# A change to a kernel

A Trainium2 kernel in raw Bass. Each change is traced through the code before it is run; then its result is given, and at the end why.

## The inputs

From the reference program:

~~~python
D_MODEL = 1024
BATCH = 1
SEQ = 512
DEPTH = 2
GRID_W = 64
CTX_LEN = 256
HEAD_DIM = 64
N_HEADS_A = 8
N_KV_A = 2
N_HEADS_B = 8
N_KV_B = 2
BRANCH_WIDTH = 512
CONV_K = 3
WINDOW = 128
Q_BLOCK = 128
N_BRANCH = 3
N_EXPERTS = 16
EXPERT_HIDDEN = 1024
CAPACITY_FACTOR = 2
ROPE_BASE = 10000.0
EPS = 1e-6
NEG_INF = -1e30
KV_A = N_KV_A * HEAD_DIM
KV_B = N_KV_B * HEAD_DIM
KV_END = 2 * KV_A + 2 * KV_B
OFF_QA = KV_END
OFF_QB = OFF_QA + N_HEADS_A * HEAD_DIM
OFF_CONV = OFF_QB + N_HEADS_B * HEAD_DIM
OFF_GATE = OFF_CONV + 3 * BRANCH_WIDTH
PROJ_WIDTH = OFF_GATE + N_BRANCH * D_MODEL
DEPTH_2 = 1
A_HEAD_DIM = 64
A_HEADS_PER_GROUP = 4
A_GROUPS = ((128, 1), (512, 4), (2048, 16))
A_HEADS = A_HEADS_PER_GROUP * len(A_GROUPS)
A_WIDTH = A_HEADS * A_HEAD_DIM
A_OUT = A_HEADS_PER_GROUP * A_HEAD_DIM
A_ROT_DIM = A_HEAD_DIM // 4
A_ROPE_THETA = 500000.0
B_HEADS = 8
B_NOPE = 64
B_ROPE = 32
B_QK = B_NOPE + B_ROPE
B_V = 64
B_Q_RANK = 512
B_KV_RANK = 256
B_ROPE_THETA = 10000.0
def setup_inputs(seed=0):
    out = dict(first_inputs(seed))
    for name, value in second_inputs(seed + 1).items():
        if name != "x":
            out[name + "_2"] = value
    return out
def setup_inputs(seed=0):
    import zlib
    import numpy as np
    out = dict(_drawn_inputs(seed))
    spreads = {}
    factors = {'g_mix': 3.532,
     'g_ffn': 4.627,
     'qg_a': 8.0,
     'kg_a': 8.0,
     'qg_b': 8.0,
     'kg_b': 8.0,
     'sink_b': 8.0,
     'b_gate_2': 64.0,
     'mla_q_norm_2': 22.68,
     'norm_mix_pre_2': 6.072,
     'mla_kv_norm_2': 8.0,
     'w_o_a_2': 3.127,
     'norm_mix_post_2': 8.0,
     'norm_mlp_pre_2': 8.0,
     'norm_mlp_post_2': 21.702}
    for name, (base, spread) in spreads.items():
        noise = np.random.default_rng([zlib.crc32(name.encode()), seed]).standard_normal(out[name].shape)
        drawn = base * np.exp(spread * noise) if base else spread * noise
        out[name] = __import__('jax').numpy.asarray(drawn.astype(out[name].dtype))
    for name, factor in factors.items():
        out[name] = (out[name] * factor).astype(out[name].dtype)
    return out
~~~

## The kernel

This version passes the check below. Parts that the changes do not touch are left out, as marked.

~~~python
from contextlib import ExitStack
import numpy as np
import concourse.bass as bass
from concourse import mybir
F32 = mybir.dt.float32
BF16 = mybir.dt.bfloat16
F32R = mybir.dt.float32r
U32 = mybir.dt.uint32
ALU = mybir.AluOpType
ACT = mybir.ActivationFunctionType
AX = mybir.AxisListType.X
D = 1024
NX = 512
NC_ = 256
T0 = NX + NC_
KD = 8
NE = 16
# ... lines 18 to 58 left out
    at, off = {}, 0
    for n, a in parts.items():
        at[n] = (off, a.shape[1])
# ... lines 62 to 71 left out
    def up(self, stage, *name):
        self.n += 1
        assert self.settled or (stage, name) not in self.value
        self.value[stage, name] = self.n
        return self.sem, 1
    def at(self, stage, *name):
        return self.sem, self.value[stage, name] if self.settled else 1
class Banks:
    def __init__(self, tiles):
        self.tiles, self.of, self.held = tiles, {}, {}
# ... lines 82 to 84 left out
    def take(self, key, *freed):
        tile, when = self.queue.pop(0)
        self.queue.append((tile, freed))
        self.of[key] = tile
        return tile, when
    def hold(self, key, *freed):
        tile, when = self.queue.pop(0)
        self.held[key] = (tile, freed)
        self.of[key] = tile
# ... lines 94 to 97 left out
    def then_inc(self, sem, by):
        return self
    def wait_ge(self, sem, value):
        return self
    def matmul(self, *a, **k):
        return self
# ... lines 104 to 109 left out
    def wait_ge(self, sem, value):
        if self.counts.get(id(sem), 0) < value:
            self.counts[id(sem)] = value
            self.e.wait_ge(sem, value)
# ... lines 114 to 129 left out
        self.tensor_copy, self.tensor_reduce, self.reciprocal = e.tensor_copy, e.tensor_reduce, e.reciprocal
# ... lines 131 to 135 left out
        self.pieces, self.units, self.n, self.unit, self.plain, self.heads = [], [], 0, {}, {}, set()
    def split(self, name, cols, *pieces):
        first, size = self.n, 0
        for srcs, many in pieces:
# ... lines 140 to 142 left out
        self.unit[name] = len(self.units)
# ... lines 144 to 152 left out
        self.first = first or range(len(aps))
    def add(self, srcs, many, kind, what):
        s = self.first[self.n] if self.n < len(self.aps) else (self.n - len(self.aps)) % self.turn
        self.n += 1
        self.count[s] += 16 * len(srcs)
        return s, srcs, many, kind, what, (self.sems[s], self.count[s])
# ... lines 159 to 172 left out
def build(nc, I, cst, cmask, crope, at, out):
    ctx = ExitStack()
    with ctx:
        def sb(name, cols, dt=F32):
            return ctx.enter_context(nc.sbuf_tensor(name, [128, cols], dt))
        def sem(name):
            return ctx.enter_context(nc.semaphore(name))
# ... lines 180 to 185 left out
        tmp = sb("tmp", 5632)
# ... lines 187 to 195 left out
        eps = sb("eps", 1)
        wr = sb("wr", 256)
        sm = sb("sm", 64)
# ... lines 199 to 201 left out
        whole = ctx.enter_context(nc.psum_tensor("ps", [128, 4096], F32))
        bank = Banks([whole[:, 1024 * i:1024 * i + 1024] for i in range(4)])
# ... lines 204 to 206 left out
        s_c, s_m, s_x, s_r, s_out, s_rows, s_sk, s_cr = (
            sem(n) for n in ("s_c", "s_m", "s_x", "s_r", "s_out", "s_rows", "s_sk", "s_cr"))
# ... lines 209 to 222 left out
        p_pt, p_xt, p_mod, p_modt, dn, p_bo, p_n, a_hd, a_sc, a_tr, a_pv, p_br, p_rt, p_xs, e_in, e_tr, e_dn, e_cb, p_out = signals(
            "p_pt", "p_xt", "p_mod", "p_modt", "dn", "p_bo", "p_n", "a_hd", "a_sc", "a_tr", "a_pv", "p_br", "p_rt", "p_xs",
            "e_in", "e_tr", "e_dn", "e_cb", "p_out")
        c_st, c_mod, hi, c_xh, c_ev, c_sq, c_ln, c_ex, n_sq, n_ln, n_rs, a_ex, a_pt, a_rb, g_sg, r_act, c_xs, e_si, e_y, c_out = signals(
            "c_st", "c_mod", "hi", "c_xh", "c_ev", "c_sq", "c_ln", "c_ex", "n_sq", "n_ln", "n_rs", "a_ex", "a_pt", "a_rb", "g_sg",
            "r_act", "c_xs", "e_si", "e_y", "c_out")
        d_st, d_mod, d_md, lo, d_y, d_xl, d_sw, d_z, d_s, d_o, d_cv, a_rm, a_ng, a_su, a_rc, a_tl, a_ov, d_wg, d_xo, r_dve, e_hb, e_ht, e_st, d_lz, d_ff, d_an, d_out = signals(
            "d_st", "d_mod", "d_md", "lo", "d_y", "d_xl", "d_sw", "d_z", "d_s", "d_o", "d_cv", "a_rm", "a_ng", "a_su", "a_rc", "a_tl", "a_ov",
            "d_wg", "d_xo", "r_dve", "e_hb", "e_ht", "e_st", "d_lz", "d_ff", "d_an", "d_out")
        l_rc, l_na, l_ma, l_an = signals("l_rc", "l_na", "l_ma", "l_an")
# ... lines 233 to 250 left out
        def expert_memory(l):
            m = Mem()
            m.stack = ctx.enter_context(ExitStack())
            if l:
                m.hbuf = AR(10240, 2048)
                m.stack.enter_context(nc.sbuf_tensor("early1", [128, EARLY[1] * SLOT], F32))
                m.taken = m.stack.enter_context(nc.sbuf_tensor("taken1", [128, 4096], F32))[:, :].rearrange("p (b d) -> p b d", b=4)
                return m
            m.hbuf = m.stack.enter_context(nc.sbuf_tensor(f"hbuf{l}", [128, 1536], F32))
            m.GC = m.stack.enter_context(nc.sbuf_tensor("gc", [128, 2048], F32R))[:, :].rearrange("p (g t) -> p g t", g=8)
            m.yc = m.stack.enter_context(nc.sbuf_tensor("yc", [128, 2048], F32R))[:, :]
            m.stack.enter_context(nc.sbuf_tensor("apart", [128, 512], F32))
# ... lines 263 to 265 left out
        MD, ME, MO = [None] * 3, [None] * 2, [None] * 2
# ... lines 267 to 270 left out
        with nc.sbuf_tensor("ada", [128, 12288], F32) as ada:
# ... lines 272 to 321 left out
        GX = gx[:, :].rearrange("p (g t) -> p g t", g=8)
        YX = [[[y[:, 1024 * j:1024 * j + 1024] for j in (0, 1)] for y in ys] for ys in ((y0, y1), (y2, y3))]
        LISTS = [[AR(R2 + 768 * i, 768) for i in range(4)], [AR(10240 + 512 * i, 512) for i in range(4)]]
        affT = aff[:, 0:96].rearrange("p (t e) -> p t e", t=6)
        TAKE, PICK = aff[:, 96:112].bitcast(U32), aff[:, 112:144]
# ... lines 327 to 399 left out
        def expert_loads(l):
            found = []
            def add(name, src, *freed):
                srcs = [(lambda b: b, src.rearrange("(p k) n -> p (k n)", k=2)) if l else
                        (lambda b: b.rearrange("p (k n) -> p k n", k=2), src.rearrange("(k p) n -> p k n", p=128))]
                if l and len(found) == STRIPS:
                    srcs = [(lambda b: b, src.rearrange("(p k) (q n) -> p (k q) n", k=2, q=4))]
                found.append((name, ES[l].add(srcs, SLOT, "plain", freed)))
# ... lines 408 to 411 left out
            def down(p):
                for f2 in range(4):
                    for x in (0, 1):
                        add(("dn", p, f2, x), I["w_e_down"][l][2 * p + x][256 * f2:256 * f2 + 256, :], e_dn, f"e{l}", p, f2)
# ... lines 416 to 448 left out
        WX = [mixer_weights(0), mixer_weights(1), None]
        EL = [expert_loads(0), None]
        for i, of in enumerate(ES[1].sems):
# ... lines 452 to 454 left out
        WX[2] = second_weights()
# ... lines 456 to 459 left out
        def halves_of(X, u):
            first, last, cols, size = X.units[u]
# ... lines 462 to 464 left out
        def split_pieces(X, u):
            first, last = X.units[u][:2]
# ... lines 467 to 476 left out
        def act_high(e, X, u, only=None):
            if u >= len(X.units):
                return
            m = MD[int(X.key[1])]
            for q, (s, srcs, many, kind, what, arrived) in split_pieces(X, u)[slice(None) if only is None else slice(only, only + 1)]:
                e.wait_ge(*arrived)
                if q > 1:
                    e.wait_ge(*multiplied(X, q - 2))
                o = 1024 * (q % 2)
                e.activation(in_heads(X, u, m.WH[:, o:o + many]), heads_of(X, u, halves.aps[s], many), ACT.Copy).then_inc(*hi.up(X.key, q))
        def dve_low(e, X, u, only=None):
# ... lines 488 to 495 left out
        def sp_dense(e, X, before, between={}):
# ... lines 497 to 505 left out
        def pe_linear3(e, X, name, M, T, key, *freed, low=None):
            u = X.unit[name]
            m = MD[int(X.key[1])]
            wh, wl = halves_of(X, u)
# ... lines 510 to 520 left out
        def pe_values3(e, X, name, chunks, low, key, *freed, behind=None):
            u = X.unit[name]
            m = MD[int(X.key[1])]
            wh, wl = halves_of(X, u)
            bufs = []
# ... lines 526 to 530 left out
            first = X.units[u][0]
# ... lines 532 to 555 left out
        def pe_aside(e, X, name, what, M, kn, o, last, key, *freed):
            u = X.unit[name]
            m = MD[int(X.key[1])]
            wh, wl = halves_of(X, u)
# ... lines 560 to 615 left out
        def dve_gain(e, pair, many=2):
# ... lines 617 to 660 left out
        def dve_fold(e, pair):
# ... lines 662 to 667 left out
            e.tensor_tensor(o, ps, b.unsqueeze(3).broadcast_to([128, 4, 4, many]), ALU.add).then_inc(*d_mod.up("mod", pair, 1))
            if n2 != 1:
                dve_gain(e, pair, many)
        def act_square(e, stage, k, src, T, bufs, total=None, seen=lambda t: t):
            if total is None:
                if k > 1:
                    e.wait_ge(*p_n.at(stage, k - 2))
                dst = bufs[k % 2]
            elif k == 0:
                dst = total
            else:
                if k > 2:
                    e.wait_ge(*l_na.at(stage, k - 2))
                dst = bufs[(k - 1) % 2]
            e.activation(seen(dst[:, 0:T]), src, ACT.Square).then_inc(*n_sq.up(stage, k))
        def pool_square(e, stage, k, T, bufs, total):
# ... lines 684 to 694 stand in the diff
            def add(src, first=False, last=False):
# ... lines 696 to 708 stand in the diff
                e.wait_ge(*w)
        def pe_square(e, stage, k, kn, T, sq):
            ps = bank.of["norm", stage]
            e.wait_ge(*n_sq.at(stage, k))
            for a, b in segs(T):
                i = e.matmul(ps[:, a:b], ones[:, :], sq[:, a:b], start=k == 0, stop=k == kn - 1)
            i.then_inc(*p_n.up(stage, k))
        def pe_total(e, stage, kn, T, total, last):
            pe_norm_take(e, stage)
            ps = bank.of["norm", stage]
            e.wait_ge(*l_na.at(stage, kn - 2))
            for a, b in segs(T):
                e.matmul(ps[:, a:b], ones[:, :], total[:, a:b], start=True, stop=False)
            e.wait_ge(*n_sq.at(stage, kn - 1))
            for a, b in segs(T):
                i = e.matmul(ps[:, a:b], ones[:, :], last[:, a:b], start=False, stop=True)
            i.then_inc(*p_n.up(stage, kn - 1))
        def act_rstd(e, stage, kn, T, n):
            r = rst[:, 0:T]
            e.wait_ge(*p_n.at(stage, kn - 1))
            e.activation(r, bank.of["norm", stage][:, 0:T], ACT.Ln, bias=eps[:, 0:1], scale=1.0 / n).then_inc(*n_ln.up(stage))
            e.wait_ge(*n_ln.at(stage))
            e.activation(r, r, ACT.Exp, scale=-0.5).then_inc(*n_rs.up(stage))
# ... lines 732 to 746 left out
        SUMS = sm[:, 32:38]
        VALUE = lambda h: KD // len(PARTS) * h
        def act_start(e):
# ... lines 750 to 757 left out
            for c in range(6):
# ... lines 759 to 761 left out
                e.activation(tmp[:, 2304 * (c % 2):2304 * (c % 2) + 1024], xload[:, c, :], ACT.Square,
                             accum_out=SUMS[:, c:c + 1]).then_inc(*n_sq.up("n0", c))
# ... lines 764 to 788 left out
            e.tensor_copy(PT[:, 0:128], bank.of["bias"][:, 0:128]).then_inc(*d_st.up("st", "bias"))
# ... lines 790 to 808 left out
            e.tensor_scalar(less[:, :], sink[:, :], -1.0, None, ALU.mult).then_inc(*d_st.up("st", "less"))
            e.wait_ge(s_m, 16)
            e.tensor_copy(MB[:, :], AR(R2, NMASK)).then_inc(*d_st.up("st", "mask"))
# ... lines 812 to 856 left out
        def act_split_mod(e, l, k):
            m, X = MD[l], WX[l]
            for w, (a, b) in enumerate(segs(T0)):
                e.wait_ge(*d_y.at(X.key, k, w))
                e.activation(m.XH[:, k, a:b], raw2[k % 2][:, a:b], ACT.Identity,
                             bias=mcol(l, 0, k, w)).then_inc(*c_xh.up(X.key, "mod", k, w))
# ... lines 863 to 910 left out
        def dve_rope(e, stage, n, T, M, sin, dst, lo_, normed, swap=SWAP16):
# ... lines 912 to 1060 left out
                e.tensor_scalar(ng, mx, -s["scale"], None, ALU.mult).then_inc(*a_ng.up(A.stage, i))
# ... lines 1062 to 1064 left out
                e.scalar_tensor_tensor(out=f(ng), in0=f(mx), scalar=-s["scale"], in1=less, op0=ALU.mult, op1=ALU.min).then_inc(*a_ng.up(A.stage, i))
                e.wait_ge(*a_ng.at(A.stage, i))
                e.tensor_tensor(f(A.small(i, 3)), f(ng), sk, ALU.add).then_inc(*a_ng.up(A.stage, i, "sink"))
        def act_soft(e, A, i):
# ... lines 1069 to 1072 left out
            src, dst = A.units(i, A.scores(i)), A.units(i, A.P[i % 3])
            for u in range(s["U"]):
                e.activation(dst[:, u], src[:, u], ACT.Exp, bias=A.small(i, 1)[:, u:u + 1], scale=s["scale"],
                             accum_out=A.small(i, 2)[:, u:u + 1]).then_inc(*a_ex.up(A.stage, i, u))
# ... lines 1077 to 1095 left out
        def load_sides(A, i, n):
            blocks, dst, shape = A.steps[i][0]["loads"][n]
            ps = turned.of[A.stage, i, n][:, 0:128 * len(blocks)]
            return dst, (ps.rearrange("p (c q) -> p c q", q=128) if shape is None else ps.rearrange("p (g c q) -> p g c q", g=shape, q=128))
        def act_turn(e, A, i):
# ... lines 1101 to 1103 left out
            dst, src = load_sides(A, i, 0)
            e.wait_ge(*a_tr.at(A.stage, i, 0))
            e.activation(dst, src, ACT.Copy).then_inc(*a_pt.up(A.stage, i))
        def dve_turn(e, A, i):
# ... lines 1108 to 1110 left out
            for n in range(1, A.last_load(i) + 1):
                dst, src = load_sides(A, i, n)
# ... lines 1113 to 1116 left out
        def pe_product(e, A, g):
            pv = A.groups[g]["pv"]
            first = A.ends[g - 1] + 1 if g else 0
# ... lines 1120 to 1143 left out
        def pe_attention(e, A):
# ... lines 1145 to 1151 left out
            for i in range(n):
                last = A.last_load(i)
# ... lines 1154 to 1192 left out
        def mixer_attention(l):
# ... lines 1194 to 1196 left out
            for br in (0, 1):
                for c in range(4):
# ... lines 1199 to 1204 left out
                    for part in range(2):
                        PT = PTB[:, len(groups) % 2]
                        steps = []
                        for qb in (2 * part, 2 * part + 1):
# ... lines 1209 to 1226 left out
                            apart = (1, len(prods)) if third is not None else (None, None)
# ... lines 1228 to 1240 left out
                    if l == 0:
# ... lines 1242 to 1245 left out
                        both = tuple(t.unsqueeze(2).broadcast_to([128, 2, 2]) for t in sinks) if br else None
# ... lines 1247 to 1269 left out
        def pe_branch0(e, br, d, dd, freed):
            X = WX[0]
            u = X.unit["b", br, d]
            wh, wl = halves_of(X, u)
# ... lines 1274 to 1435 left out
        def pe_choice(e, l):
# ... lines 1437 to 1451 left out
            for k in range(KD):
                for a, b, cap, c0, c1 in sides:
                    e.matmul(lg[:, 16 * c0:16 * c1].rearrange("p (c e) -> p c e", e=16), modv[:, l, 24 + k, c0 // 4:c0 // 4 + 1].broadcast_to([128, 128]),
                             wrv[:, l, k].unsqueeze(1).broadcast_to([128, c1 - c0, 16]), start=k == 0 and c0 == 0, stop=False,
                             skip_group_check=True)
# ... lines 1457 to 1459 left out
            for n, of in enumerate((A1v[:, 1, 1, :, 0], modv[:, 1, 24:32, 0]) if l else ()):
                for j in (0, 1):
                    for h in (0, 1):
                        o = 520 + 8 * n + j
                        i = e.matmul(lg[64 * h:64 * h + 64, o:o + 7:2], ident[:, j:128:2], of[:, h:8:2], start=False, stop=True,
                                     skip_group_check=True)
# ... lines 1466 to 1475 left out
            for a, b, cap, c0, c1 in sides:
                r = 8 * c0
                for c in range(c0, c1):
                    i = e.matmul(ps[r:r + 16, 128 * (c - c0):128 * (c - c0) + 128], affT[:, c, :], ident, start=c == c0, stop=True,
                                 skip_group_check=True)
# ... lines 1481 to 1529 left out
        def act_rows(e, l, n, half=0):
# ... lines 1531 to 1537 left out
            for k in range(4 * half, 4 * half + 4) if l else range(KD):
                if l:
                    e.activation(XS1[:, n % 4, k], tile[:, 128 * (k % 4):128 * (k % 4) + 128], ACT.Identity, bias=RS1[:, 8 + k:9 + k],
                                 scale=RS1[:, k:k + 1]).then_inc(*c_xs.up(st, n, k))
                    continue
                for w, (a, b) in enumerate(((0, 64), (64, 96))):
                    e.activation(XS0[:, n % 4, k, a:b], tile[:, 128 * k + a:128 * k + b], ACT.Identity, bias=mcol(0, 3, k, w),
                                 scale=A1v[:, 0, 1, k, w:w + 1]).then_inc(*c_xs.up(st, n, *((k,) if w else (k, "x"))))
# ... lines 1546 to 1562 left out
        def dve_choice(e, l):
# ... lines 1564 to 1599 left out
            for r in range(8):
                p = 48 if l == 0 and r < 4 else 16
                dst = (W0, W1)[r % 2]
# ... lines 1603 to 1620 left out
                e.tensor_copy(TAKE[0:64, :], ps[0:64, 0:16]).then_inc(*r_dve.up(st, "take", "x"))
                e.tensor_scalar(TAKE[64:96, :], ps[64:96, 512:528], float(NX), None, ALU.add).then_inc(*r_dve.up(st, "take"))
                e.tensor_copy(PICK[:, 16:32], ps[:, 528:544]).then_inc(*r_dve.up(st, "pick", "c"))
            else:
                e.tensor_copy(TAKE[:, 0:8], ps[:, 16:24]).then_inc(*r_dve.up(st, "take"))
            e.tensor_copy(PICK[:, 0:16], ps[:, 16:32]).then_inc(*r_dve.up(st, "pick"))
        MANY = NE // 2
# ... lines 1628 to 1633 left out
        HW0 = [tmp[:, 4096 + 768 * i:4864 + 768 * i] for i in range(2)]
        HW1 = [tmp[:, 4096 + 512 * i:4608 + 512 * i] for i in range(3)]
# ... lines 1636 to 1653 left out
        def back_tile(l, p, k):
            if l:
                t = PC[:, 512 * (k % 2):512 * (k % 2) + 512]
                return t, None
            t = P3 if k % 2 else (P0, P1)[(JOB["dn", p] + (2 if p < MANY - 1 else 1)) % 2]
            return t[:, 0:512], t[:, 512:768]
# ... lines 1660 to 1662 left out
        def dve_gates(e, l):
# ... lines 1664 to 1666 left out
            for p in range(MANY):
                e.tensor_scalar(GX[:, p, :], K("iota"), PICK[:, p:p + 1], None, ALU.is_equal).then_inc(*d_lz.up(st, "gx", p))
# ... lines 1669 to 1671 left out
            for g in range(MANY):
                for h in (0, 1):
                    r, p = slice(64 * h, 64 * h + 64), ctx_pair(g // 2, g % 2, h)
                    e.tensor_scalar(MO[0].GC[r, g, :], K("iota")[r, 0:NC_], PICK[r, 16 + p:17 + p], None,
                                    ALU.is_equal).then_inc(*d_lz.up(st, "gc", g, h))
        def pe_back(e, l, p, norm=None):
            st = f"e{l}"
            pairs = batch(l, p)
# ... lines 1680 to 1702 stand in the diff
                i.then_inc(*e_cb.up(st, p, k))
            if p == MANY - 1:
                pe_squares_tail(e, f"n{l + 1}", SUMMED[l], T0 - NC_ * l, norm_bufs(l), norm_total(l))
        SUMMED = (5, 4)
# ... lines 1707 to 1713 stand in the diff
                e.wait_ge(*e_hb.at("e1", NE - 1))
            else:
                e.wait_ge(*e_st.at("e0", MANY - 1))
        def dve_back(e, l, p):
            st = f"e{l}"
            for k in range(KD):
                e.wait_ge(*e_cb.at(st, p, k))
                x, c = back_tile(l, p, k)
                if c is not None:
                    e.scalar_tensor_tensor(out=XT[:, k, 512:768], in0=c, scalar=mcol(l, 5, k, 1), in1=XT[:, k, 512:768],
                                           op0=ALU.mult, op1=ALU.add).then_inc(*d_xo.up(st, p, k, "c"))
                e.scalar_tensor_tensor(out=XT[:, k, 0:512], in0=x, scalar=mcol(l, 5, k, 0), in1=XT[:, k, 0:512],
                                       op0=ALU.mult, op1=ALU.add).then_inc(*d_xo.up(st, p, k))
# ... lines 1727 to 1848 left out
        def act_outer(e, l, p):
# ... lines 1850 to 1852 left out
            e.activation(YX[l][p % 2][0], ps[:, :], ACT.Copy, scale=PICK[:, 8 + p:9 + p]).then_inc(*e_y.up(st, p))
            if l == 0:
                for h in (0, 1):
                    r = ctx_rows(p, h)
                    e.activation(YC[p // 2 % 2][0][r, 512 * h:512 * h + 512], pc[r, :], ACT.Copy,
                                 scale=PICK[r, 24 + p:25 + p]).then_inc(*e_y.up(st, p, "c", h))
        def act_experts(e, l):
            st = f"e{l}"
            for x in range(NE):
# ... lines 1862 to 1869 left out
                if l and x // 2 + 1 < MANY:
                    act_rows(e, l, x // 2 + 1, x % 2)
                act_silu(e, l, x)
                if x % 2 == 0 and x:
                    act_outer(e, l, x // 2 - 1)
            if l == 0:
# ... lines 1876 to 1889 stand in the diff
            pa, pb = main(("in", x)), side(("in", x))
            e.wait_ge(*e_si.at(st, x))
            if l:
                h = HW1[x % 3]
                e.tensor_tensor(h, h, pa[:, 512:1024], ALU.mult).then_inc(*e_hb.up(st, x))
            else:
                hx, hc = HW0[x % 2][:, 0:512], HW0[x % 2][:, 512:768]
                e.tensor_tensor(hx, hx, pa[:, 512:1024], ALU.mult).then_inc(*e_hb.up(st, x, 0))
                e.wait_ge(*e_si.at(st, x, "c"))
                e.tensor_tensor(hc, hc, pb[:, 256:512], ALU.mult).then_inc(*e_hb.up(st, x))
# ... lines 1900 to 1912 left out
        def dve_outer(e, l, p):
# ... lines 1914 to 1916 left out
            hi_, lo_ = YX[l][p % 2]
            e.scalar_tensor_tensor(out=lo_, in0=ps[:, :], scalar=PICK[:, 8 + p:9 + p], in1=hi_.bitcast(F32), op0=ALU.mult,
                                   op1=ALU.subtract).then_inc(*e_st.up(st, *((p,) if l else (p, "x"))))
            if l == 0:
                for h in (0, 1):
# ... lines 1922 to 1924 left out
                    e.scalar_tensor_tensor(out=YC[p // 2 % 2][1][r, o], in0=pc[r, :], scalar=PICK[r, 24 + p:25 + p],
                                           in1=YC[p // 2 % 2][0][r, o].bitcast(F32), op0=ALU.mult,
                                           op1=ALU.subtract).then_inc(*e_st.up(st, *((p,) if h else (p, "c"))))
        def dve_experts(e, l):
# ... lines 1929 to 1935 left out
                p = x // 2 - 1
                if x % 2 == 0 and x:
                    dve_outer(e, l, p)
                if x % 2 and p >= 0 and batch(l, p):
                    dve_back(e, l, p)
# ... lines 1941 to 1946 stand in the diff
            e.wait_ge(s_hs, 160 if l else 96)
            e.wait_ge(*r_dve.at(st, "take"))
            for n in range(MANY if l else NE):
                if n >= m:
                    e.wait_ge(*p_xs.at(st, n - m, l))
                p = 128 if l else 96
                e.indirect_dma_start(MO[l].taken[0:p, n % m], None, h2d[l],
                                     bass.IndirectOffsetOnAxis(ap=TAKE[0:p, n:n + 1], axis=0)).then_inc(s_g[n % m], 16)
            for k in range(1, SUMMED[l]):
                pool_square(e, f"n{l + 1}", k, T0 - NC_ * l, norm_bufs(l), norm_total(l))
# ... lines 1957 to 1963 left out
        PD = AR(Z + 11264, 2048), AR(Z + 13312, 2048)
        OA = ch(17408, 2)
        KH, QH, VH = ch(2048, 8), ch(6144, 8), AR(Z + 10240, 2048).rearrange("p (c d) -> p c d", c=4)
        QC, KV, KP, OB = ch(12288, 4), ch(14336, 2), ch(15360, 1), ch(15360, 4)
        MX, FO, FF = ch(2048, 8), ch(6144, 8), ch(0, 32)
# ... lines 1969 to 1975 stand in the diff
            for k in range(KD):
                e.wait_ge(*d_y.at(stage, k))
                e.activation(x2.XH[:, k, 0:NX], raw2[k % 2][:, 0:NX], ACT.Copy).then_inc(*c_xh.up(stage, k))
        def dve_split_gain(e, stage, base):
            def low(k):
                e.wait_ge(*c_xh.at(stage, k))
                e.tensor_tensor(x2.XL[:, k, 0:NX], raw2[k % 2][:, 0:NX], x2.XHf[:, k, 0:NX], ALU.subtract).then_inc(*d_xl.up(stage, k))
            for k in range(KD):
                if k > 1:
                    e.wait_ge(*d_xl.at(stage, k - 2))
                e.scalar_tensor_tensor(out=runs(raw2[k % 2][:, 0:NX]), in0=X_(k), scalar=colB(base + k), in1=runs(rst[:, 0:NX]),
                                       op0=ALU.mult, op1=ALU.mult).then_inc(*d_y.up(stage, k))
# ... lines 1988 to 1990 left out
        def dilated_attention():
            groups = []
            PTD = AR(Z + 11264, 6144).rearrange("p (b c q) -> p b c q", b=2, c=12)
            for c in (0, 1):
                val = lambda g, j, h: VD[:, j, 256 * g + 64 * (2 * c + h):256 * g + 64 * (2 * c + h) + 64]
                for part in (0, 1):
                    PT = PTD[:, len(groups) % 2]
                    steps = []
                    for b, r in enumerate((2 * part, 2 * part + 1)):
# ... lines 2000 to 2033 left out
        def pe_second(e):
# ... lines 2035 to 2089 left out
            pe_total(e, "no", KD, NX, tmp[:, 2304:2816], sqr[0])
            pe_norm_take(e, "nf")
            def back_take(c):
                ps, when = bank.take(("back", c), c_out.at("fin", "back", 3) if c == 3 else d_out.at("fin", "back", c))
                for w in when:
                    e.wait_ge(*w)
            def back(k, c):
                e.wait_ge(*(l_an if k % 2 else d_an).at("no", "x", k))
                i = e.transpose(bank.of["back", c][:, k * 128:(k + 1) * 128], X_(k)[:, c], ident)
                if k == KD - 1:
                    i.then_inc(*p_out.up("back", c))
            for c in range(3):
                back_take(c)
            for k in range(KD):
                for c in range(3):
                    back(k, c)
                pe_square(e, "nf", k, KD, NX, sqr[k % 2])
            back_take(3)
            for k in range(KD):
# ... lines 2109 to 2139 stand in the diff
            for c in range(12):
                act_high(e, X2, c + 1)
                act_rope_in(e, "ra", c, NX, 128, 1.0, dn.at("x2", X2.unit["a", c]), False)
            for n in range(3):
                act_high(e, X2, X2.unit["v", n] + 1)
                e.wait_ge(*dn.at("x2", X2.unit["v", n]))
                e.activation(VD[:, :, 256 * n:256 * n + 256], bank.of[("x2", "v", n), 0].rearrange("p (c d) -> p c d", c=4),
                             ACT.Copy).then_inc(*c_ev.up("x2", "v", n))
            e.wait_ge(*d_o.at("ra", 11))
            act_attention(e, AD)
            for c in range(6):
                if c < 4:
                    act_high(e, X2, X2.unit["c", c] + 1)
# ... lines 2153 to 2155 left out
                e.activation((QC[:, c, :] if c < 4 else KV[:, c - 4, :]), bank.of["x2", "c", c][:, 0:NX], ACT.Copy).then_inc(*c_ev.up("x2", "c", c))
                if c == 3:
                    act_high(e, X2, X2.unit["c", 4] + 1)
# ... lines 2159 to 2161 left out
                if c == 4:
                    act_high(e, X2, X2.unit["c", 5] + 1)
# ... lines 2164 to 2216 left out
            for k in range(KD):
                e.wait_ge(*(l_an if k % 2 else d_an).at("no", "x", k))
                act_square(e, "nf", k, X_(k), NX, sqr, seen=runs)
            act_rstd(e, "nf", KD, NX, D)
            e.dma_start(gain, I["norm_mlp_post_2"].rearrange("(o n) -> o n", o=1).broadcast_to([128, D])).then_inc(s_sk, 16)
            act_split_gain(e, "ffgain")
            def ahead(f):
                e.wait_ge(*d_ff.at("ff", f))
                if f > 9:
                    e.wait_ge(*dn.at("x2", X2.unit["f2", f - 8]))
                elif f > 1:
                    e.wait_ge(*dn.at("x2", X2.unit["f1", 31]))
                e.activation(ff_tile(x2.XH, f), halved(FF[:, f, :], f), ACT.Copy).then_inc(*c_xh.up("ff", f))
            for f in range(32):
                act_high(e, X2, X2.unit["f1", f] + 1)
# ... lines 2232 to 2235 left out
                if f == 0:
                    e.wait_ge(*p_out.at("back", 3))
                    e.activation(BACK[3], quarters(bank.of["back", 3]), ACT.Copy).then_inc(*c_out.up("fin", "back", 3))
            for f in range(2, 4):
                ahead(f)
            for f in range(32):
# ... lines 2242 to 2258 stand in the diff
                e.scalar_tensor_tensor(out=dst[:, k, :], in0=dst[:, k, :], scalar=colB(base + k), in1=rst[:, 0:NX],
                                       op0=ALU.mult, op1=ALU.mult).then_inc(*d_an.up(stage, k))
        def dve_add_normed(e, sig, stage, src, base):
            e.wait_ge(*n_rs.at(stage[0]))
            for k in range(KD):
                if k > 1:
                    e.wait_ge(*(l_an if k % 2 else sig).at(stage[1], "x", k - 2))
                y = raw2[k % 2][:, 0:NX]
                e.scalar_tensor_tensor(out=y, in0=src(k), scalar=colB(base + k), in1=rst[:, 0:NX], op0=ALU.mult,
                                       op1=ALU.mult).then_inc(*sig.up(stage[1], "y", k))
                if k % 2 == 0:
                    e.wait_ge(*sig.at(stage[1], "y", k))
                    e.tensor_tensor(X_(k), X_(k), runs(y), ALU.add).then_inc(*sig.up(stage[1], "x", k))
        def pool_add_normed(e, sig, stage):
            for k in range(1, KD, 2):
                e.wait_ge(*sig.at(stage, "y", k))
                e.tensor_tensor(X_(k), X_(k), runs(raw2[k % 2][:, 0:NX]), ALU.add).then_inc(*l_an.up(stage, "x", k))
        def dve_second(e):
            def out_low(d):
                e.wait_ge(*c_xh.at("out", d))
                e.tensor_tensor(x2.XL[:, d, 0:NX], MX[:, d, :], x2.XHf[:, d, 0:NX], ALU.subtract).then_inc(*d_xl.up("out", d))
            e.wait_ge(*n_rs.at("n2"))
            dve_split_gain(e, "gain", 16)
# ... lines 2282 to 2323 left out
                        e.tensor_tensor(g if br else MX[:, dd, :], g, bank.of["x2", "b", br, dd][:, 0:NX], ALU.mult).then_inc(*d_wg.up("x2", t))
# ... lines 2325 to 2329 left out
                e.tensor_copy(FO[:, d, :], bank.of["x2", "o", d][:, 0:NX]).then_inc(*d_xo.up("x2", d))
            dve_add_normed(e, d_an, ("no", "no"), lambda k: FO[:, k, :], 24)
            for c in range(3):
                e.wait_ge(*p_out.at("back", c))
                e.tensor_copy(BACK[c], quarters(bank.of["back", c])).then_inc(*d_out.up("fin", "back", c))
            e.wait_ge(*n_rs.at("nf"))
            e.wait_ge(*l_an.at("no", "x", 7))
            dve_split_gain(e, "ffgain", 32)
            def ahead(f):
                e.wait_ge(*c_xh.at("ff", f))
                e.tensor_tensor(ff_tile(x2.XL, f), halved(FF[:, f, :], f), ff_tile(x2.XHf, f), ALU.subtract).then_inc(*d_xl.up("ff", f))
            for f in range(32):
                dve_low(e, X2, X2.unit["f1", f] + 1)
                e.wait_ge(*c_ev.at("x2", "f1", f))
                e.tensor_tensor(FF[:, f, :], FF[:, f, :], FF[:, f, :], ALU.mult).then_inc(*d_ff.up("ff", f))
                if 2 < f < 5:
                    ahead(f - 3)
            for f in range(2, 4):
                ahead(f)
            for f in range(32):
                dve_low(e, X2, X2.unit["f2", f] + 1)
# ... lines 2351 to 2365 stand in the diff
                pool_rope(e, "ra", c, 128, rope[:, 0])
            pool_rope(e, "rp", 0, 96, rope[:, 2])
            for h in range(8):
                pool_rope(e, "ru", h, 96, rope[:, 2])
            for d in range(KD):
                e.wait_ge(*d_wg.at("x2", 8 + d))
                e.tensor_tensor(MX[:, d, :], MX[:, d, :], work[(8 + d) % 5][:, 0:NX], ALU.add).then_inc(*l_ma.up("x2", 8 + d))
# ... lines 2373 to 2381 stand in the diff
                pe_proj(e, l)
                projected(e, l)
                pe_attention(e, AT[l])
                attended(e, l)
                pe_merge(e, l)
# ... lines 2387 to 2418 left out
        def sp_experts(e, l):
            X = WX[l]
            last = {}
# ... lines 2422 to 2470 left out
        def sp_program(e):
# ... lines 2472 to 2481 left out
            def after_experts(l):
                last = {}
                for name, x in EL[l]:
                    last[x[0]] = x[4]
                def wait(e, s):
                    f = last[(RING1[0] if l else 0) + s // 2]
                    e.wait_ge(*f[0].at(*f[1:]))
                return wait
            sp_dense(e, WX[0], mods_first)
            sp_experts(e, 0)
            first = lambda X, name: next(p for p, x in enumerate(X.pieces) if x[3:5] == ("split", X.units[X.unit[name]][0]))
            sp_dense(e, WX[1], after_experts(0), {first(WX[1], ("g", 0, 5)): sp_queries, first(WX[1], ("g", 1, 5)): sp_first_branch,
                                                  first(WX[1], ("g", 2, 5)): sp_last_branch})
            sp_experts(e, 1)
            def ropes(e):
                e.wait_ge(*d_xo.at("e1", 7, KD - 1))
# ... lines 2498 to 2507 stand in the diff
            s.settled, s.n = True, 0
        bank.start([()] * 4)
        block = ctx.enter_context(nc.Block())
        @block.tensor
        def _(e):
# ... lines 2513 to 2538 left out
    c, at, masks, rope = constants()
# ... lines 2540 to 2547 left out
~~~

## The check

Each version is built for the chip and then run in the instruction-level simulator with its race detector on. The run must end, and the outputs must be finite and agree with the reference within bounds. A version can fail by a data race, a semaphore race, a deadlock, NaN or inf, wrong values, a read of memory that it has not written, or a refusal by the build. The simulator fills memory that was never written with NaN and refuses most reads of bytes that still belong to an earlier tile.

## Change 1, to the kernel above

~~~diff
--- before.py
+++ after.py
@@ -684,11 +684,17 @@
             e.wait_ge(*n_sq.at(stage, k))
             if k > 1:
                 e.wait_ge(*l_na.at(stage, k - 1))
-            e.tensor_tensor(total[:, 0:T], total[:, 0:T], bufs[(k - 1) % 2][:, 0:T], ALU.add).then_inc(*l_na.up(stage, k))
+            e.tensor_tensor(total[:, 0:T], total[:, 0:T], bufs[(k - 1) % len(bufs)][:, 0:T], ALU.add).then_inc(*l_na.up(stage, k))
+        def dve_last_squares(e, stage, T, bufs):
+            e.wait_ge(*n_sq.at(stage, KD - 1))
+            one, other = tail_buf(bufs, KD - 1)[:, 0:T], tail_buf(bufs, KD - 2)[:, 0:T]
+            e.tensor_tensor(one, one, other, ALU.add).then_inc(*d_an.up(stage, "last squares"))
+        def tail_buf(bufs, k):
+            return bufs[(k - 1) % len(bufs)]
         def act_square_tail(e, stage, k, many, src, T, bufs, total, seen=lambda t: t):
-            if k > 2:
-                e.wait_ge(*(l_na.at(stage, k - 2) if k - 2 < many else p_n.at(stage, k - 2)))
-            dst = bufs[(k - 1) % 2] if k else total
+            if k > len(bufs):
+                e.wait_ge(*l_na.at(stage, k - len(bufs)))
+            dst = tail_buf(bufs, k) if k else total
             e.activation(seen(dst[:, 0:T]), src, ACT.Square).then_inc(*n_sq.up(stage, k))
         def pe_squares_tail(e, stage, many, T, bufs, total):
             ps = bank.of["norm", stage]
@@ -696,13 +702,13 @@
                 for a, b in segs(T):
                     i = e.matmul(ps[:, a:b], ones[:, :], src[:, a:b], start=first, stop=last)
                 return i
-            e.wait_ge(*n_sq.at(stage, many))
-            add(bufs[(many - 1) % 2], first=True).then_inc(*p_n.up(stage, many))
+            for k in range(many, KD - 2):
+                e.wait_ge(*n_sq.at(stage, k))
+                add(tail_buf(bufs, k), first=k == many)
             e.wait_ge(*l_na.at(stage, many - 1))
             add(total)
-            for k in range(many + 1, KD):
-                e.wait_ge(*n_sq.at(stage, k))
-                add(bufs[(k - 1) % 2], last=k == KD - 1).then_inc(*p_n.up(stage, k))
+            e.wait_ge(*d_an.at(stage, "last squares"))
+            add(tail_buf(bufs, KD - 1), last=True).then_inc(*p_n.up(stage, KD - 1))
         def pe_norm_take(e, stage):
             ps, when = bank.take(("norm", stage), n_ln.at(stage))
             for w in when:
@@ -1680,23 +1686,32 @@
             if p == MANY - 1:
                 pe_norm_of(e, l)
             e.wait_ge(*e_y.at(st, p))
-            e.wait_ge(*e_st.at(st, p))
+            apart = l == 0 and p == MANY - 1
+            e.wait_ge(*(e_st.at(st, p, "x") if apart else e_st.at(st, p)))
             e.wait_ge(*d_lz.at(st, *(("gx", MANY - 1) if l else ("gc", MANY - 1, 1))))
             if l == 0:
                 x = min(2 * p + 2, NE - 1)
                 e.wait_ge(*c_xs.at(st, min(2 * p + 5, NE - 1), 7))
                 e.wait_ge(*e_ht.at(st, x))
                 e.wait_ge(*e_si.at(st, x, "hc"))
+            def latent(k):
+                x, c = back_tile(l, p, k)
+                for n, q in enumerate(pairs):
+                    for j in (0, 1):
+                        i = e.matmul(x, YX[l][q % 2][j][:, 128 * k:128 * k + 128], GX[:, q, :], start=n == 0 and j == 0,
+                                     stop=q == p and j == 1)
+                return i
             for k in range(KD):
                 x, c = back_tile(l, p, k)
                 if k > 1:
                     e.wait_ge(*d_xo.at(st, p, k - 2))
                 elif l and p:
                     e.wait_ge(*d_xo.at(st, p - 1, KD - 1))
-                for n, q in enumerate(pairs):
-                    for j in (0, 1):
-                        i = e.matmul(x, YX[l][q % 2][j][:, 128 * k:128 * k + 128], GX[:, q, :], start=n == 0 and j == 0,
-                                     stop=q == p and j == 1)
+                if not (apart and k == 1):
+                    i = latent(k)
+                if apart and k == 0:
+                    latent(1)
+                    e.wait_ge(*e_st.at(st, p))
                 for j in (0, 1) if c is not None else ():
                     i = e.matmul(c, YC[p // 2 % 2][j][:, 128 * k:128 * k + 128], MO[0].GC[:, 2 * (p // 2) + k // 4, :], start=j == 0,
                                  stop=j == 1)
@@ -1707,7 +1722,8 @@
         def norm_total(l):
             return MO[1].hbuf[:, 1536:2048] if l else tmp[:, 4096:4864]
         def norm_bufs(l):
-            return [MO[l].hbuf[:, 768 * i:768 * i + 768] for i in range(2)]
+            both = [MO[l].hbuf[:, 768 * i:768 * i + 768] for i in range(2)]
+            return both + ([HW1[0], HW1[1]] if l else [HW0[1]])
         def pe_norm_of(e, l):
             bank.of["norm", f"n{l + 1}"] = P0 if l else PC
             if l:
@@ -1876,14 +1892,14 @@
                 act_flip(e, NE - 1)
             act_outer(e, l, MANY - 1)
             T = T0 - NC_ * l
+            e.activation(sm[:, 16:17], eps[:, 0:1], ACT.Ln, bias=eps[:, 0:1]).then_inc(*n_ln.up(st, "set"))
             for k in range(KD):
-                if k == 6:
-                    act_high(e, WX[l + 1], 0)
                 e.wait_ge(*d_xo.at(st, MANY - 1, k))
                 if l:
                     act_square_tail(e, "n2", k, SUMMED[1], X_(k), T, norm_bufs(l), norm_total(l), runs)
                 else:
                     act_square_tail(e, "n1", k, SUMMED[0], XT[:, k, 0:T], T, norm_bufs(l), norm_total(l))
+            act_high(e, WX[l + 1], 0)
             act_rstd(e, f"n{l + 1}", KD, T, D)
         def dve_inner(e, l, x):
             st = f"e{l}"
@@ -1941,6 +1957,7 @@
             dve_flip(e, l, NE - 1)
             dve_outer(e, l, MANY - 1)
             dve_back(e, l, MANY - 1)
+            dve_last_squares(e, f"n{l + 1}", T0 - NC_ * l, norm_bufs(l))
             dve_low(e, WX[l + 1], 0)
         def pool_experts(e, l):
             st, m = f"e{l}", 4 if l else 2
@@ -1969,7 +1986,7 @@
         quarters = lambda t: t.rearrange("p (a n) -> p a n", a=4)
         OUT, SQ = ([quarters(AR(Z + a + 1024 * c, 1024)) for c in range(4)] for a in (0, 8192))
         BACK = [XT[:, 0:4, NX:T0], XT[:, 4:8, NX:T0], quarters(AR(Z + 16384, 1024)), quarters(AR(Z + 17408, 1024))]
-        gain, ssq, scale = tmp[:, 4096:5120], sm[:, 0:4], sm[:, 8:12]
+        gain, ssq, scale, over = tmp[:, 4096:5120], sm[:, 0:6], sm[:, 8:12], sm[:, 24:28]
         X2 = WX[2]
         x2 = MD[2]
         def act_split_gain(e, stage):
@@ -2109,31 +2126,41 @@
                 back(k, 3)
             for f in range(32):
                 pe_linear3(e, X2, ("f1", f), 128, NX, ("x2", "f1", f), c_ev.at("x2", "f1", f), low=(lambda k: d_xl.at("ffgain", k)) if f == 0 else None)
-            for f in range(32):
+            def down(f, c, ns):
                 wh, wl = halves_of(X2, X2.unit["f2", f])
+                ps = bank.of["acc", c]
+                for p, (h, w) in enumerate(((x2.XH, wh), (x2.XH, wl), (x2.XL, wh))):
+                    for n in ns:
+                        i = e.matmul(ps[:, n:n + 512], ff_part(h, f)[c], w[:, 0, n:n + 512], start=f == 0 and p == 0, stop=f == 31 and p == 2,
+                                     skip_group_check=True)
+                return i
+            def down_ready(f):
                 e.wait_ge(*d_xl.at("ff", f))
                 e.wait_ge(*lo.at("x2", X2.units[X2.unit["f2", f]][1] - 1))
+            for f in range(30):
+                down_ready(f)
                 for c in range(4):
                     if f == 0:
-                        ps, when = bank.take(("acc", c), d_out.at("fin", "y", c))
+                        ps, when = bank.take(("acc", c), d_out.at("fin", "y", c) if c < 3 else d_out.at("fin", "y", 3, 512))
                         for w in when:
                             e.wait_ge(*w)
-                    ps = bank.of["acc", c]
-                    for p, (h, w) in enumerate(((x2.XH, wh), (x2.XH, wl), (x2.XL, wh))):
-                        for n in (0, 512):
-                            i = e.matmul(ps[:, n:n + 512], ff_part(h, f)[c], w[:, 0, n:n + 512], start=f == 0 and p == 0, stop=f == 31 and p == 2,
-                                         skip_group_check=True)
-                    if f == 31 and c < 3:
-                        i.then_inc(*p_out.up("acc", c))
+                    i = down(f, c, (0, 512))
                 i.then_inc(*dn.up("x2", X2.unit["f2", f]))
+            for c in range(3):
+                for f in (30, 31):
+                    if c == 0:
+                        down_ready(f)
+                    i = down(f, c, (0, 512))
+                i.then_inc(*p_out.up("acc", c))
+            for n in (0, 512):
+                down(30, 3, (n,))
+                down(31, 3, (n,)).then_inc(*p_out.up("acc", 3, n))
         def ff_part(t, f):
             return [aside(t, f)[:, c // 2, 128 * (c % 2):128 * (c % 2) + 128] if f < 2 else t[:, f % 8, 128 * c:128 * c + 128] for c in range(4)]
         def ff_tile(t, f):
             return aside(t, f) if f < 2 else t[:, f % 8, 0:NX]
         def halved(t, f):
             return t.rearrange("p (h t) -> p h t", h=2) if f < 2 else t
-        def multiplied_out(c):
-            return p_out.at("acc", c) if c < 3 else dn.at("x2", X2.unit["f2", 31])
         sqm = [tmp[:, 4096:4608], tmp[:, 4608:5120]]
         def act_second(e):
             act_split_gain(e, "gain")
@@ -2242,17 +2269,22 @@
                 act_high(e, X2, X2.unit["f2", f] + 1)
                 if f and f + 3 < 32:
                     ahead(f + 3)
-            e.activation(sm[:, 16:17], eps[:, 0:1], ACT.Ln, bias=eps[:, 0:1]).then_inc(*n_ln.up("set"))
-            for c in range(4):
-                e.wait_ge(*multiplied_out(c))
+            e.activation(sm[:, 16:17], eps[:, 0:1], ACT.Sqrt, bias=eps[:, 0:1]).then_inc(*n_ln.up("set"))
+            for c in range(3):
+                e.wait_ge(*p_out.at("acc", c))
                 e.activation(SQ[c], quarters(bank.of["acc", c]), ACT.Square, accum_out=ssq[:, c:c + 1]).then_inc(*n_sq.up("ne", c))
-            e.wait_ge(*n_sq.at("ne", 3))
-            e.activation(scale, ssq, ACT.Ln, bias=eps[:, 0:1], scale=1.0 / D).then_inc(*n_ln.up("ne"))
-            e.wait_ge(*n_ln.at("ne"))
-            e.activation(scale, scale, ACT.Exp, scale=-0.5).then_inc(*n_rs.up("ne"))
-            e.wait_ge(*d_out.at("fin", "y", 0))
-            e.wait_ge(*n_rs.at("ne"))
-            e.activation(OUT[0], OUT[0], ACT.Copy, scale=scale[:, 0:1]).then_inc(*c_out.up("fin", "z", 0))
+                e.wait_ge(*n_sq.at("ne", c))
+                e.activation(scale[:, c:c + 1], ssq[:, c:c + 1], ACT.Sqrt, bias=eps[:, 0:1], scale=1.0 / D).then_inc(*n_ln.up("ne", c))
+            for n in (0, 512):
+                e.wait_ge(*p_out.at("acc", 3, n))
+                e.activation(SQ[3][:, n // 256:n // 256 + 2], quarters(bank.of["acc", 3])[:, n // 256:n // 256 + 2], ACT.Square,
+                             accum_out=ssq[:, 3 + n // 512:4 + n // 512]).then_inc(*n_sq.up("ne", 3, n))
+                if n == 0:
+                    e.wait_ge(*n_sq.at("ne", 3, 0))
+                    e.activation(ssq[:, 5:6], ssq[:, 3:4], ACT.Identity, bias=eps[:, 0:1], scale=1.0 / D).then_inc(*n_ln.up("ne", 3, 0))
+            e.wait_ge(*n_ln.at("ne", 3, 0))
+            e.wait_ge(*n_sq.at("ne", 3, 512))
+            e.activation(scale[:, 3:4], ssq[:, 4:5], ACT.Sqrt, bias=ssq[:, 5:6], scale=1.0 / D).then_inc(*n_ln.up("ne", 3))
         def dve_norm(e, stage, dst, kn, base):
             e.wait_ge(*n_rs.at(stage))
             for k in range(kn):
@@ -2351,15 +2383,28 @@
                 if f and f + 3 < 32:
                     ahead(f + 3)
             e.wait_ge(s_sk, 16)
-            for c in range(4):
-                e.wait_ge(*n_sq.at("ne", c))
+            def inverse(c):
+                e.wait_ge(*n_ln.at("ne", c))
+                e.reciprocal(over[:, c:c + 1], scale[:, c:c + 1]).then_inc(*d_out.up("fin", "over", c))
+                e.wait_ge(*d_out.at("fin", "over", c))
+            for c in range(3):
+                e.wait_ge(*p_out.at("acc", c))
                 e.tensor_tensor(OUT[c], quarters(bank.of["acc", c]), quarters(gain), ALU.mult).then_inc(*d_out.up("fin", "y", c))
-            e.wait_ge(*n_rs.at("ne"))
+                inverse(c)
+                e.wait_ge(*d_out.at("fin", "y", c))
+                e.scalar_tensor_tensor(out=OUT[c], in0=OUT[c], scalar=over[:, c:c + 1], in1=BACK[c], op0=ALU.mult,
+                                       op1=ALU.add).then_inc(*d_out.up("fin", "out", c))
+            part = lambda t, n: t[:, n // 256:n // 256 + 2]
+            for n in (0, 512):
+                e.wait_ge(*p_out.at("acc", 3, n))
+                e.tensor_tensor(part(OUT[3], n), part(quarters(bank.of["acc", 3]), n), part(quarters(gain), n),
+                                ALU.mult).then_inc(*d_out.up("fin", "y", 3, n))
             e.wait_ge(*c_out.at("fin", "back", 3))
-            for c in range(1, 4):
-                e.wait_ge(*d_out.at("fin", "y", c))
-                e.scalar_tensor_tensor(out=OUT[c], in0=OUT[c], scalar=scale[:, c:c + 1], in1=BACK[c], op0=ALU.mult,
-                                       op1=ALU.add).then_inc(*d_out.up("fin", "out", c))
+            inverse(3)
+            for n in (0, 512):
+                e.wait_ge(*d_out.at("fin", "y", 3, n))
+                e.scalar_tensor_tensor(out=part(OUT[3], n), in0=part(OUT[3], n), scalar=over[:, 3:4], in1=part(BACK[3], n), op0=ALU.mult,
+                                       op1=ALU.add).then_inc(*d_out.up("fin", "out", 3, n))
         def pool_second(e):
             e.wait_ge(s_cr, 16)
             for c in range(12):
@@ -2373,9 +2418,6 @@
             for k in range(1, KD - 1):
                 pool_square(e, "no", k, NX, sqr, tmp[:, 2304:2816])
             pool_add_normed(e, d_an, "no")
-            e.wait_ge(*d_out.at("fin", "back", 0))
-            e.wait_ge(*c_out.at("fin", "z", 0))
-            e.tensor_tensor(OUT[0], OUT[0], BACK[0], ALU.add).then_inc(*l_an.up("fin", "out", 0))
         def pe_program(e):
             pe_start(e)
             for l in (0, 1):
@@ -2498,10 +2540,13 @@
                 e.dma_start(AR(Z, 2048), crope[:, 0:2048]).then_inc(s_cr, 16)
             sp_dense(e, WX[2], after_experts(1), {6: ropes})
             ov = out[0].rearrange("(i r) (a n) -> i r a n", r=4, a=4)
-            for c in (1, 2, 3, 0):
-                e.wait_ge(*(d_out if c else l_an).at("fin", "out", c))
+            for c in range(3):
+                e.wait_ge(*d_out.at("fin", "out", c))
                 e.dma_start(ov[:, c], OUT[c]).then_inc(s_out, 16)
-            e.wait_ge(s_out, 64)
+            for n in (0, 512):
+                e.wait_ge(*d_out.at("fin", "out", 3, n))
+                e.dma_start(ov[:, 3, n // 256:n // 256 + 2], OUT[3][:, n // 256:n // 256 + 2]).then_inc(s_out, 16)
+            e.wait_ge(s_out, 80)
         for count in (pe_program, act_program, dve_program, pool_program):
             count(Tally())
         for s in SIG:
~~~

### Trace

1. Hunks in order.
 - `pool_square` indexes `bufs` modulo `len(bufs)`.
 - New `dve_last_squares` adds squares 6 and 7 on VectorE. `act_square_tail` gets a new wait.
 - `pe_squares_tail` multiplies squares `many`..5, then the total, then the summed buffer.
 - `pe_back`: for l=0, p=7, the x part of k=0 and k=1 is put ahead of the full `e_st` wait in its own body; `pe_norm_of`, called before, still waits the full `e_st`.
 - `norm_bufs`: 3 buffers for l=0 (`HW0[1]`), 4 for l=1 (`HW1[0]`, `HW1[1]`).
 - `act_experts`: an Ln into `sm[:, 16:17]`, and `act_high` after the squares.
 - `ssq` becomes `sm[:, 0:6]`, `over` is `sm[:, 24:28]`.
 - `pe_second`: the last two f steps are reordered and chunk 3 is split by bank.
 - `act_second`, `dve_second`, `pool_second` and the output DMA get a new finish with Sqrt and reciprocal; `s_out` goes to 80.

2. Buffers for l=0: `SUMMED[0]`=5 and `bufs` = h0, h1, HW0[1]. `tail_buf(k)` is `bufs[(k-1)%3]`: k=1 h0, 2 h1, 3 HW0[1], 4 h0, 5 h1, 6 HW0[1], 7 h0. Pool covers k=1..4 with l_na(1..4). ScalarE at k>3 waits `l_na.at(k-3)`: k=4 needs l_na 1, k=5 needs l_na 2, k=6 needs l_na 3, k=7 needs l_na 4. All four exist, and l_na(k) is the read of slot (k-1)%3 by Pool, since `pool_square` has the same modulus. Slot of k=7 is h0, last held by k=4: closed by l_na 4.

3. For l=1: `SUMMED`=4, four buffers. k=1..4 use 0..3, k=5 0, 6 1, 7 2. Waits: k=5 needs l_na 1, k=6 l_na 2, k=7 l_na 3. Pool loops `range(1, 4)`, so 1..3 exist. PE reads k=4 (slot 3) and k=5 (slot 0); neither is overwritten by 6 or 7. The l=0 PE read is k=5 (h1), with 6 and 7 in slots 2 and 0. No PE read needs a guard, so the removed `p_n` waits are covered.

4. Does `dve_last_squares` see both squares? It waits n_sq(7). Square 6 was issued earlier on the same ScalarE queue, strict FIFO, and the semaphore counts up by one per instruction, so the value of n_sq 7 includes 6. It writes `one`=slot of 7, which PE reads after `d_an.at(stage, "last squares")`. The order of semaphore names on d_an: `up` numbers by call order, one call in `dve_experts` per l. For l=1 it precedes the second layer's d_an uses on the same engine. Consistent.

5. Matmul flags in `pe_squares_tail`, l=0: `range(5, 6)` gives k=5 with first=True; total; then the summed buffer with last=True and p_n 7. Sums: total holds 0..4, plus 5, plus 6+7. For l=1: k=4 first, k=5, total 0..3, then 6+7. Eight squares each. `add` returns the last matmul, and `act_rstd` waits p_n(KD-1). Earlier p_n increments are gone, and the only printed readers were the removed lines. `pe_total` and others use other stages.

6. New buffer memory. HW0[1] is tmp 4864:5632 and `norm_total(0)` is tmp 4096:4864 = HW0[0]. HW0[1] served odd experts, the last being x=15, read by the transposes of `pe_flip` on PE. The square k=3 write follows d_xo(7, 3) of VectorE, which follows e_cb(7, 3) on PE, which follows PE's earlier work on expert 15, whose outer product feeds e_y(7). Transposes of h precede the outer. Closed by `e.wait_ge(*d_xo.at(st, MANY - 1, k))`. VectorE's own writes of h precede. For l=1, HW1[0] is x%3=0 (x=15), HW1[1] is x=13; tmp 4096:5120. The same chain covers them. `MO[1].hbuf` total stays at 1536:2048. The partition width is 512 for T=512, and HW1 slots are 512 wide.

7. Does l=1 collide with later users of tmp 4096:5120? `sqm` and `gain` lie there. `sqm` writes come after n2's rstd on ScalarE, which waited p_n(7), so PE has read slot 2 (HW1[0]) as k=7 and slot 3 as k=4. `raw2` and others are in omitted lines; with l=0, `tmp[:,4864:5632]` next writers in mixer 1 come after rstd as well, except `act_high`/`dve_low` which use MD. Where MD's WH sits is not printed, but the old code already ran these there.

8. `pe_back` apart: p=7, l=0. e_st(7,"x") precedes e_st(7) (numbers in order: "x", "c", final). Trip k=0: `latent(0)` writes x of k=0; then `latent(1)` writes back_tile k=1, P3[0:512]; then wait e_st(7); then c of k=0, signalled e_cb(7,0). Trip k=1: no latent, `i` is assigned by the c matmuls since c is not None at l=0. Was P3 free before k=1's turn? The old k=1 had no wait beyond the initial ones, since k>1 only. The old initial waits include full e_st(7); that line is now replaced by "x", but `pe_norm_of`, called before it, still waits full e_st(7). What does the tile at k=0,1 hold? `dve_outer` for l=0 reads `ps` then `pc` for the context parts. The tile `pc` sits in is in left-out lines.

9. Could P3 or the k=0 tile (P0 or P1) hold `pc` or `ps` at p=7, so that PE writes while VectorE or ScalarE reads it? e_y(7): `e_y.at(st, p)` is the value of the x copy only; the c copies of ScalarE come later, as e_y(7,"c",h). Previously, e_st(7) implied the context copies, because the VectorE c step reads YC[0] which ScalarE wrote, so it waits on e_y "c" (lines 1922 to 1924, left out). `pe_norm_of` still waits e_st(7) at l=0, so the x matmuls of k=0,1 begin only after pc is read. Tile names in print: main(("in",x)), side(("in",x)), P0, P1, P3, PC. For l=0, `pe_norm_of` puts the norm in PC at p=7, so PC is not the back tile. The tile for k=0 is (P0,P1)[(JOB["dn",7]+1)%2], chosen opposite to, or alternating with, the job's own. If main alternates P0/P1 by job, job dn 7 occupies (P0,P1)[JOB%2], and +1 gives the other, so ps is not that tile. Side tiles, with context widths of 512, plausibly lie in PC or P3; print does not say. k%2 uses P3 with x at 0:512 (its first bank) and c at 512:768.

10. If pc lay in P3, the early `latent(1)` would overwrite it, though only after its reads. The `pc` is 512 columns wide (`pc[r, :]` goes to 512 columns of YC), hence one bank, in P3 or PC. The norm takes PC through `pe_norm_of`, called before the e_y wait, and norm matmuls only occur after the back. The `if l:` wait that follows it is only for l=1; for l=0 the `else` waits `e_st.at("e0", MANY - 1)`, the full e_st(7). If side alternates between PC and P3, job order decides; the deciding lines are left out. The change's own deliberate choice of running x at k=1 in P3 fits pc in PC. No printed line shows an overlap.

11. Finish, PE. f runs 0..29, then c=0..2 each with 30, 31, then c=3 by halves. `down_ready` for 30, 31 at c=0. dn of f2 30 and 31 is no longer raised: who waits for it? `act_high` for unit f2 31 runs at f=30; its waits go through `multiplied(X, q-2)`, piece 29. `ahead(f)` waits at most f-8=23. Weight DMA after the last units: none printed for X2. `multiplied_out` is gone with its user. In the value numbering, dn of 0..29 is unaffected. Bank 3 start flag: f=0, p=0 per n. p_out("acc",3,0) comes after bank n=0 is complete while PE writes bank n=512: separate banks, 512 fp32 each.

12. Does weight 31 fit with 30 live? Its halves are two slots (o = 1024*(q%2)), 31 waits multiplied 29, whose dn is raised in the f loop. Closed. XH slots f%8: 30, 31 distinct.

13. PSUM reads. ScalarE's Square of acc c and VectorE's multiply of acc c now both wait only `p_out.at("acc", c)`. Formerly VectorE waited `n_sq.at("ne", c)`, so ScalarE had finished before VectorE read the bank. Does another line order them now? VectorE's `tensor_tensor(OUT[c], quarters(bank.of["acc", c]), ...)` precedes `inverse(c)`, which holds the only wait on ScalarE. For c=0 both engines start on p_out(acc,0) with the same two banks, all 128 partitions, no order either way. The same holds for each half of c=3.

14. The Trainium skill's PSUM page states that ScalarE-read with VectorE-read on one bank and quadrant raises `PSUM_COLLISION`, reads against reads included. Whether the race detector counts it is a property of the check, which names "a PSUM bank conflict among them" under races.

15. Remaining: Sqrt and reciprocal values. scale = sqrt(ssq/D+eps); chunk 3: `ssq[:,5]` = first half/D+eps as bias, plus second half/D. Right. `over` sm 24:28 is written before read; `ssq` at 0:6 stays clear of scale 8:12. Bank 3 wait `d_out("fin","y",3,512)` concerns no later taker. Output DMAs: 5×16=80. BACK[0], BACK[1], BACK[2] were written by VectorE itself long before, and its waits on its own `d_xl` in `dve_split_gain` since then cover those writes. Copy of OUT[0] is gone with Pool's add, whose readers are gone. All close.

16. Ranking: the unordered ScalarE and VectorE reads of each acc bank are certain by construction, met at c=0, with nothing printed to close them. The early x matmuls at step 9 are held behind e_st(7). The forecast is that the run is reported for a bank conflict between the Square and the multiply.

Verdict before the run: it fails with a data race (chance of passing: 24 in 100).

### Result

The version failed with a data race.

~~~text
PsumBankConflict: PSUM bank conflict (core 0): Activation READ(ps) and the earlier DVE READ(ps) both use PSUM bank 4, partitions 0-31, and nothing orders them: the earlier instruction is DVE instruction #2054 and engine Activation is only synchronized with DVE instructions through #2053.
Prior Instruction I-24948 : DVE TensorTensor wait:S[p_out]>=5 out=[dt.float32@arena_set+6144:[[24576, 128], [1, 1024]]] in=[dt.float32@ps_set+2048:[[4096, 128], [1, 1024]], dt.float32@tmp_set+4096:[[5632, 128], [1, 1024]]] op=AluOpType.mult  update:S[d_out]++1
Current Instruction I-20651 : ACT Activation wait:S[p_out]>=5 out=[dt.float32@arena_set+14336:[[24576, 128], [1, 1024]], dt.float32@sm_set:[[64, 128], [1, 1]]] in=[dt.float32@ps_set+2048:[[4096, 128], [1, 1024]], 0, 1, 0] func=ActivationFunctionType.Square  update:S[n_sq]++1
~~~

## Trying a fix

Step 13 found it. Both instructions wait `S[p_out]>=5`, the value for chunk 0, and read `ps_set+2048`, bank 4; DVE #2054 is the multiply, I-20651 the Square. The multiplies need `n_sq` waits, the order that the change removed, on both halves of chunk 3 too.

~~~diff
--- before.py
+++ after.py
@@ -2389,5 +2389,5 @@
                 e.wait_ge(*d_out.at("fin", "over", c))
             for c in range(3):
-                e.wait_ge(*p_out.at("acc", c))
+                e.wait_ge(*n_sq.at("ne", c))
                 e.tensor_tensor(OUT[c], quarters(bank.of["acc", c]), quarters(gain), ALU.mult).then_inc(*d_out.up("fin", "y", c))
                 inverse(c)
@@ -2397,5 +2397,5 @@
             part = lambda t, n: t[:, n // 256:n // 256 + 2]
             for n in (0, 512):
-                e.wait_ge(*p_out.at("acc", 3, n))
+                e.wait_ge(*n_sq.at("ne", 3, n))
                 e.tensor_tensor(part(OUT[3], n), part(quarters(bank.of["acc", 3]), n), part(quarters(gain), n),
                                 ALU.mult).then_inc(*d_out.up("fin", "y", 3, n))
~~~

Each Square completes before VectorE reads its banks, and it started only after the matching `p_out`, so TensorE's writes are ordered too. ScalarE waits on nothing from these multiplies, so no cycle arises, and no increment is added, so no count shifts. The run had reached the finish, which speaks for the earlier hunks. What remains is a fault later in the finish, such as in the split chunk 3, or a wrong value. Chance of passing: 86 in 100.

The patched version passed the check.

The run confirms that ordering each multiply behind its `Square` is enough for the check; the patched version was not run on a chip. The patch cures the fault. It gives up the overlap of the two reads of one chunk, or of one half of chunk 3, but keeps that between the multiply of half 0 and the `Square` of half 512. The split of chunk 3, the Sqrt and the reciprocal stay. No run tested the earlier hunks alone.

## Why change 1 failed

The rule is on the Trainium skill's PSUM page: two engines on one bank and quadrant collide, reads against reads included. Before the change, `e.wait_ge(*n_sq.at("ne", c))` ahead of each multiply kept the reads apart. By that page a chip raises `PSUM_COLLISION`, ends with status 1004, and colliding readers mostly get wrong data, so it would be harmed if the reads overlap (not run).

The trace in hindsight. The forecast before the change was run was right. Step 13 decided it, and step 14 brought the rule for reads. One statement in step 14 is false: the check as printed names a data race and a semaphore race, and the quoted words "a PSUM bank conflict among them" do not stand in it. Steps 9 and 10 rested on left-out lines about where `pc` sits, and step 12 on the left-out `multiplied`. The patched version keeps the early `latent(1)`, the removal of the last two `dn` signals and the squares over three buffers (l=0) and four (l=1), and it passed. That closes those doubts for the simulator only. Step 14's doubt whether the detector counts read against read is settled: it does.

To carry over. When a rewrite replaces a wait between two engines that read the same PSUM accumulator by a wait on the matmul alone, check that some other wait still keeps their reads apart, since reads of one bank and quadrant by two engines at the same time collide too.
